# A change to a kernel

A Trainium2 kernel in raw Bass. Each change is traced through the code before it is run; then its result is given, and at the end why.

## The inputs

From the reference program:

~~~python
D_MODEL = 1024
BATCH = 1
SEQ = 512
DEPTH = 2
CTX_LEN = 256
GRID_W = 64
D_MIX = D_MODEL
D_CONV = D_MIX // 2
CONV_WIDTH = 31
H_MLSTM = 4
D_MLSTM = D_MIX - D_CONV
HD_MLSTM = D_MLSTM // H_MLSTM
MLSTM_CHUNK = 64
N_GATES = 4
EVEN_IN = 2 * D_CONV + 4 * D_MLSTM + N_GATES * H_MLSTM
D_POOL = D_MIX // 4
POOL_WINDOWS = (2, 4, 8, 16)
POOL_GROUP = D_POOL // len(POOL_WINDOWS)
HEAD_DIM = 128
N_Q_HEADS = (D_MIX - D_POOL) // HEAD_DIM
N_KV_HEADS = 2
Q_PER_KV = N_Q_HEADS // N_KV_HEADS
D_Q = N_Q_HEADS * HEAD_DIM
D_KV = N_KV_HEADS * HEAD_DIM
ODD_IN = D_POOL + D_Q + 2 * D_KV
Q_BLOCK = 128
ROPE_THETA = 10000.0
D_FF = 256 * ((8 * D_MODEL // 3 + 255) // 256)
FFN_CONV_WIDTH = 3
N_EVEN = (DEPTH + 1) // 2
N_ODD = DEPTH // 2
EPS = 1e-6
ADA_STD = 0.5
kernel_name = 'hybrid_conv_mlstm_pool_gqa_dit_block'
~~~

The reference program's inputs, by name, type and shape:

~~~text
x: float32 [1, 512, 1024]
c: float32 [1, 1024]
ctx: float32 [1, 256, 1024]
c_ctx: float32 [1024]
ada_w: float32 [2, 1024, 6144]
ada_b: float32 [2, 6144]
mix_pre_g: float32 [2, 1024]
mix_post_g: float32 [2, 1024]
ffn_pre_g: float32 [2, 1024]
ffn_post_g: float32 [2, 1024]
ffn_w_in: float32 [2, 1024, 5632]
ffn_conv_w: float32 [2, 3, 2816]
ffn_w_out: float32 [2, 2816, 1024]
even_w_in: float32 [1, 1024, 3088]
even_w_out: float32 [1, 1024, 1024]
conv_dw_w: float32 [1, 31, 512]
conv_ln_g: float32 [1, 512]
conv_ln_b: float32 [1, 512]
mlstm_gate_b: float32 [1, 4, 4]
mlstm_norm_g: float32 [1, 512]
odd_w_in: float32 [1, 1024, 1536]
odd_w_out: float32 [1, 1024, 1024]
pool_w: float32 [1, 4, 64, 64]
pool_scale: float32 [1, 256]
q_norm_g: float32 [1, 128]
k_norm_g: float32 [1, 128]
~~~

## The kernel

This version passes the check below. Parts that the changes do not touch are left out, as marked.

~~~python
from collections import namedtuple
from contextlib import ExitStack
import numpy as np
import concourse.bass as bass
from concourse import mybir
F32 = mybir.dt.float32
F32R = mybir.dt.float32r
ALU = mybir.AluOpType
ACT = mybir.ActivationFunctionType
AX = mybir.AxisListType
P = 128
D = 1024
KD = D // P
LAT = 512
CTX = 256
T = LAT + CTX
NT = T // P
NL = LAT // P
# ... lines 19 to 22 left out
HEADS = 4
HD = 128
GATE_COL = 3072
VW = HD + 1
N_VECTORS = 19
N_Q, N_KV = 6, 2
WINDOWS = (2, 4, 8, 16)
FFN_GROUPS = (8, 8, 6)
SEGS = {T: ((0, LAT), (LAT, T)), LAT: ((0, LAT),)}
HALF = TAPS // 2
# ... lines 33 to 43 left out
        self.eng, self.sem, self.count, self.reg, self.per, self.first = eng, sem, 0, None, 0, 0
    def done(self, ins):
        self.count += 1
        ins.then_inc(self.sem, 1)
        return self.value()
    def value(self):
        return self.count if self.reg is None else self.reg * self.per + self.count
    def wait(self, value=None):
        self.eng.wait_ge(self.sem, self.value() if value is None else value)
    def loop(self, reg, per):
        self.reg, self.per, self.first = reg, per, self.count
# ... lines 55 to 66 left out
        for g, size in enumerate(FFN_GROUPS):
# ... lines 68 to 76 left out
    for name, nt, ktiles in (("out0", NT, KD), ("down00", NT, 8), ("down01", NT, 8), ("down02", NT, 6),
                             ("out1", NL, KD), ("down10", NL, 8), ("down11", NL, 8), ("down12", NL, 6)):
# ... lines 79 to 87 left out
Chunk = namedtuple("Chunk", "vectors seq per_seq cols per_cols")
# ... lines 89 to 93 left out
EVEN = [Chunk((0, 1), q, 0, 4 + q, 0) for q in range(2)]
# ... lines 95 to 103 stand in the diff
        if s < NL:
# ... lines 105 to 113 left out
FIRST_TOUCH = [x[0] for x in TOUCHES]
# ... lines 115 to 121 stand in the diff
    U, G, N_GRANULES = plan()
    TOK = token_stages()
    ctx = ExitStack()
    with ctx:
        used = {}
        def sem(name):
            if name not in used:
                used[name] = ctx.enter_context(nc.semaphore(name))
            return used[name]
        base = (nc.sbuf_base + 31) // 32 * 32
        top = nc.sbuf_usable_end
        at = [base]
        def place(name, shape, dt=F32, offset=None):
            size = int(np.prod(shape[1:])) * (2 if dt == mybir.dt.bfloat16 else 4)
            if offset is None:
                offset = at[0]
                at[0] += (size + 31) // 32 * 32
                assert at[0] <= top, (name, at[0] - top)
            assert offset + size <= top, name
            return nc.alloc_sbuf_tensor_at(name, shape, dt, offset=offset)
        x = place("x", [P, NT, D])
        H0 = at[0]
        h_hi = place("h_hi", [P, KD, T], F32R)
        h_lo = place("h_lo", [P, KD, T], F32R)
        RAW = at[0]
        raw = place("raw", [P, 2, 4, 256])
        W_HI = at[0]
# ... lines 149 to 154 stand in the diff
        vec1 = place("vec1", [P, 84])
# ... lines 156 to 161 left out
        ysq = small[:, 36:48].rearrange("p (j q) -> p j q", q=2)
# ... lines 163 to 172 stand in the diff
        v_tok = place("v_tok", [P, NT, HEADS, VW], offset=A0 + 49152)
        EP0 = A0 + 49152 + 12384
# ... lines 175 to 180 left out
        ln_root = place("ln_root", [P, T], offset=ADA + 2048)
# ... lines 182 to 193 stand in the diff
        SCR = A0 + 73728
# ... lines 195 to 203 left out
        ada_0 = place("ada_0", [P, 6, KD, 2 * P], offset=A0)
# ... lines 205 to 215 stand in the diff
        rope = place("rope", [P, 2, LAT], offset=A0 + 28672)
# ... lines 217 to 230 left out
        acc = ctx.enter_context(nc.psum_tensor("acc", [P, 2, 2, 2 * 512], F32))
# ... lines 232 to 236 left out
        raw_full = [sem("raw_full0"), sem("raw_full1")]
        high, low = sem("w_high"), sem("w_low")
        unit_done = sem("unit_done")
        set_free = [sem("set0_free"), sem("set1_free")]
        ada_full = [sem(f"ada_full{q}") for q in range(4)]
        ada_used, ada_out = sem("ada_used"), sem("ada_out")
        adam_full = [sem("adam_full0"), sem("adam_full1")]
        adam_used = sem("adam_used")
        h_ready, h0_ready = sem("h_ready"), sem("h0_ready")
# ... lines 246 to 250 left out
        xt_full, xt_taken, cols_used, cols_taken = (sem(n) for n in ("xt_full", "xt_taken", "cols_used", "cols_taken"))
        gates_set, gates_out, gates_in = sem("gates_set"), sem("gates_out"), sem("gates_in")
        def psum_free(eng, u, i=0):
            eng.wait_ge(set_free[u % 2], u // 2 + 1 + i)
        def psum_full(eng, u, i=0):
            eng.wait_ge(unit_done, u + 1 + 2 * i)
        def psum_read(eng, u, i=0):
            eng.wait_ge(set_free[u % 2], u // 2 + 2 + i)
# ... lines 259 to 261 left out
        w_even_out = a["even_w_out"][0].rearrange("(k p) n -> p k n", p=P)
        w_odd = a["odd_w_in"][0].rearrange("(k p) n -> p k n", p=P)
        w_odd_out = a["odd_w_out"][0].rearrange("(k p) n -> p k n", p=P)
# ... lines 265 to 270 stand in the diff
            s_ = (U["turned"] + j // 3) % 2
# ... lines 272 to 299 left out
        def granule_used(eng, name, m):
            t = TOK[name]
            a, g = divmod(m, t.half)
            if g < t.half - 1:
                eng.wait_ge(part_used, t.granules + a * (t.half - 1) + g + 1)
            else:
                tiles_full(eng, name, a, t.nt - 1)
# ... lines 307 to 310 left out
        def load(sp, n, src, i=0):
            sp.wait_ge(low, n + 3 + 4 * i)
            kt = src.shape[1]
            sp.dma_start(raw[:, n % 2, 0:kt, :], src).then_inc(raw_full[n % 2], 16)
        def load_unit(sp, n, w, col, i=0):
            for part in range(2):
                load(sp, n + part, w[:, 4 * part:4 * part + 4, bass.ds(col, 256)], i)
        def load_token(sp, name, w, first, k):
            n, half = G[name] + k, TOK[name].half
# ... lines 320 to 326 stand in the diff
                sp.dma_start(ada_w[:, part], w_ada[l][:, 2 * part:2 * part + 2, bass.ds(cols * 512, 512)]
                             ).then_inc(ada_full[part], 16)
        @block.sync
        def _(sp):
# ... lines 331 to 397 left out
            def gates_everywhere(row, dst, streams):
                for s in range(streams):
                    sp.dma_start(dst[:, s, :], g_dram[row + s].partition_broadcast(P)).then_inc(gates_in, 16)
            def load_beside(name, w, first, order):
                seq, l, cols = BESIDE[name]
                for what, k in order:
                    if what == "k":
# ... lines 405 to 418 stand in the diff
                    for j in range(2):
                        load_unit(sp, G["in1"] + 2 * j, w, 256 * j)
                    sp.wait_ge(unit_done, U["in1"])
# ... lines 422 to 497 left out
        def ada_columns(pe, u, i, c, of):
# ... lines 499 to 504 left out
            return last
        def beside_columns(pe, name, e):
            pe.wait_ge(ada_used, 4 * (BESIDE[name][0] + e) + 8)
# ... lines 508 to 514 stand in the diff
            s = u % 2
            psum_free(pe, u, i)
            for part in range(2):
                slot = (n + part) % 4
                pe.wait_ge(low, n + part + 5 + 4 * i)
# ... lines 520 to 533 left out
        def first_products(pe, u, n, rhs, segs, ready, between):
            for e, (t0, t1) in enumerate(segs):
                for x in range(2):
# ... lines 537 to 539 left out
                    for part in range(2):
                        m_ = n + 2 * x + part
                        if not e:
                            pe.wait_ge(low, m_ + 5)
                        if not x and not part:
                            ready(e)
                        for kk in range(4):
# ... lines 547 to 554 stand in the diff
                    between(2 * e + x)
        def turn(pe, name, j):
            q = TOK[name].chain + j
            pe.wait_ge(xn_ready, NT + q + 1)
            if j >= 2:
                pe.wait_ge(t_ready, KD + q - 1)
                pe.wait_ge(t_other, q - 1)
# ... lines 562 to 580 stand in the diff
                        if j >= 2:
                            pe.wait_ge(tile_free, t.tiles + (j - 2 if j < 4 else nt + j - 2) + 1)
                        if j == 1 and name in BESIDE:
                            pe.wait_ge(cols_taken, list(BESIDE).index(name) + 1)
                        for g in range(half):
# ... lines 586 to 590 left out
                            if g == half - 1:
                                last.then_inc(unit_done if j == nt - 1 else tile_full, 1)
# ... lines 593 to 596 left out
# ... lines 597 to 607 stand in the diff
                            pe.wait_ge(cols_taken, list(BESIDE).index(name) + 1)
                        last = step(a, g, j)
                        if g == half - 1:
# ... lines 611 to 618 stand in the diff
                pass
            def transpose(dst, src, rows_=P):
                return nc.tensor.transpose(dst, src, ident[0:rows_, 0:rows_])
# ... lines 622 to 698 left out
            def weigh(hd, q):
                for e, (d, t0, t1) in STEPS[q]:
                    pe.wait_ge(sem("p_ready"), 16 * hd + e + 1)
                    for t in range(t0 // P, t1 // P):
                        b, c = divmod(6 * d + t, 3)
                        dst = acc[:, 0, b // 2, (b % 2) * 512 + c * VW:(b % 2) * 512 + (c + 1) * VW]
                        last = nc.tensor.matmul(dst, probs[e % 4][:, t * P - t0:t * P - t0 + P], v_tok[:, ORDER[q], hd, :],
                                                start=(q, d, t) == FIRST_TOUCH[b], stop=(q, d, t) == LAST_TOUCH[b],
                                                skip_group_check=True)
                    last.then_inc(sem("p_used"), 1)
# ... lines 709 to 719 left out
            for z, (kind, hd, q) in enumerate(ITEMS):
# ... lines 721 to 728 left out
                        pe.wait_ge(sem("merged_ready"), of + 1)
# ... lines 730 to 737 left out
                else:
# ... lines 739 to 748 stand in the diff
                        pe.wait_ge(sem("sums_taken_rev"), hd)
                    weigh(*pending)
                pending = (hd, q) if kind == "S" else None
                if not z:
                    spread_sums(lambda t, t0, t1, c: ln_sq[t][:, t0:t1], 1, lambda t: pe.wait_ge(sem("ln_sq_ready"), t + 1)
                                ).then_inc(sem("ln_var"), 1)
                    psum_free(pe, U["mlstm"] + 1)
# ... lines 756 to 761 stand in the diff
                segs, nt = SEGS[tokens], tokens // P
                for g, off, count, chunks in SEGMENTS[l]:
# ... lines 764 to 775 left out
                    if off + count == FFN_GROUPS[g] // 2:
# ... lines 777 to 783 stand in the diff
# ... lines 784 to 888 left out
        def _(act):
            sa = Steps(act, sem("act_step"))
            mods_flat = mods[:, :, :, :, :].rearrange("p l c k s -> p l (c k) s")
            def take_high(n, i=0):
# ... lines 893 to 899 stand in the diff
# ... lines 900 to 948 left out
            def edge(name, l, comp):
# ... lines 950 to 966 stand in the diff
# ... lines 967 to 975 left out
# ... lines 976 to 984 stand in the diff
# ... lines 985 to 1105 left out
            def conv_silu(first):
                for t in (first, first + 1):
                    act.wait_ge(sem("conv_normed"), t + 1)
                    for (t0, t1), c in conv_segs:
                        last = nc.scalar.activation(conv_u[:, t, c:c + t1 - t0], conv_u[:, t, c:c + t1 - t0], ACT.Silu,
                                                    bias=vec0[:, 84 + t:85 + t], scale=vec0[:, 80 + t:81 + t])
                    sa.done(last)
            def conv_high(t):
                sa.wait()
                for (t0, t1), c in conv_segs:
                    last = nc.scalar.activation(h_hi[:, t, t0:t1], conv_u[:, t, c:c + t1 - t0], ACT.Copy)
                last.then_inc(sem("conv_high"), 1)
            def finish(hd):
                act.wait_ge(sem("h_summed"), hd + 1)
                for j in range(NT):
                    if hd and not j:
                        act.wait_ge(sem("hss_ready"), hd)
                    last = nc.scalar.activation(sq_junk[:, j, :], h_tok[:, j, :], ACT.Square, accum_out=hss[:, 0, j:j + 1])
                last.then_inc(sem("hss_ready"), 1)
                act.wait_ge(sem("hss_recip"), hd + 1)
# ... lines 1126 to 1132 stand in the diff
                for e, (d, t0, t1) in STEPS[q][first:end]:
# ... lines 1134 to 1139 left out
            for kind, hd, q in ITEMS:
                if kind == "S":
# ... lines 1142 to 1144 left out
                    if (hd, q) == (0, 1):
# ... lines 1146 to 1167 stand in the diff
                act.wait_ge(sem("pads_zero"), l + 1)
# ... lines 1169 to 1174 stand in the diff
                            take_ada(1, u, chunks[0], i)
# ... lines 1176 to 1182 stand in the diff
# ... lines 1183 to 1261 left out
        def _(dve):
            sd = Steps(dve, sem("dve_step"))
# ... lines 1264 to 1274 stand in the diff
                        w, scale = ada_w[:, k // 2, k % 2, :], cond[:, k, x_:x_ + 1]
                        if not k:
                            ins = nc.vector.tensor_scalar(of[e], w, scale, None, ALU.mult)
                        else:
                            if k % 2 == 0:
                                dve.wait_ge(ada_used, used(k - 1))
                            else:
                                sd.wait(sd.value() - (nv - 1))
                            ins = nc.vector.scalar_tensor_tensor(of[e], w, scale, of[e], ALU.mult, ALU.add)
                        if k % 2 and e == nv - 1:
                            ins.then_inc(ada_used, 1)
                        else:
                            sd.done(ins)
# ... lines 1288 to 1294 stand in the diff
            def gain_scale(l, comp, col, streams=2):
                for s in range(streams):
                    last = nc.vector.scalar_tensor_tensor(mods[:, l, comp, :, s], mods[:, l, comp, :, s], 1.0,
                                                          (vec1 if l else vec0)[:, col:col + KD], ALU.add, ALU.mult)
                return last
            def gain_gate(l, comp, col, streams=2):
                for s in range(streams):
                    last = vt(mods[:, l, comp, :, s], mods[:, l, comp, :, s], (vec1 if l else vec0)[:, col:col + KD], ALU.mult)
                return last
# ... lines 1304 to 1322 left out
            def summed(name, g, a, j):
# ... lines 1324 to 1333 left out
                else:
                    ins = nc.vector.tensor_copy(dst, src)
                if a and j == t.nt - 1:
# ... lines 1337 to 1363 stand in the diff
                    for m in range(t.half - 1):
# ... lines 1365 to 1370 left out
            def edge(name, l, comp, rows_in):
# ... lines 1372 to 1374 left out
                def normed(j):
                    q = t.chain + j
                    dve.wait_ge(x_new, q + 1)
# ... lines 1378 to 1388 stand in the diff
                    for j in range(nt):
# ... lines 1390 to 1396 stand in the diff
                            normed(j - 1)
# ... lines 1398 to 1420 left out
                if not mixer:
# ... lines 1422 to 1429 stand in the diff
            nc.vector.memset(ones[:, :], 1.0).then_inc(sem("ones_set"), 1)
# ... lines 1431 to 1548 left out
            def conv_normed(t):
# ... lines 1550 to 1554 left out
                last.then_inc(sem("conv_normed"), 1)
            def conv_low(t):
                dve.wait_ge(sem("conv_high"), t + 1)
                for (t0, t1), c in conv_segs:
                    last = vt(h_lo[:, t, t0:t1], conv_u[:, t, c:c + t1 - t0], h_hi[:, t, t0:t1].bitcast(F32), ALU.subtract)
# ... lines 1560 to 1566 stand in the diff
            def weighted(z, hd, q, first, end):
                nonlocal masked
                for e, (d, t0, t1) in STEPS[q][first:end]:
# ... lines 1570 to 1577 left out
                    nc.vector.scalar_tensor_tensor(p_, acc[:, 1, z % 2, t0:t1], scale, p_, ALU.mult, ALU.mult
# ... lines 1579 to 1584 stand in the diff
                                                           gcols[:, 2 + d, :, hd + 4 * d].rearrange("p (b c) -> p b c", b=2),
                                                           ALU.mult, ALU.max))
                sd.wait()
                vt(den[:, 1, 2:4, :], sums[1], den[:, 0, 2:4, :], ALU.max).then_inc(sem("den_read"), 1)
# ... lines 1589 to 1594 left out
                    dve.wait_ge(sem("merged_ready"), hd)
                nc.vector.tensor_tensor(h_tok[:, :, :].rearrange("p (b c) t -> p b c t", b=2), head_sums_of(0),
                                        w_[:, 0:NT].rearrange("p (b c) -> p b c", b=2).unsqueeze(3).to_broadcast([P, 2, 3, HD]),
                                        ALU.mult).then_inc(sem("sums_taken_fwd"), 1)
            def reverse_sums(hd):
                dve.wait_ge(sem("sums_taken_rev"), hd + 1)
                dve.wait_ge(sem("sums_taken_fwd"), hd + 1)
                for t in range(NT):
# ... lines 1603 to 1628 stand in the diff
                    conv_inverse(256 * (q - 2))
                if (hd, q) == (0, 1):
                    unit_low(28)
# ... lines 1632 to 1660 stand in the diff
                    last = nc.vector.memset(gpad[:, :, c:c + 1], 0.0)
                last.then_inc(sem("pads_zero"), 1)
                for g, off, count, chunks in SEGMENTS[l]:
                    tile, pair = sum(FFN_GROUPS[:g]) + 2 * off, FT // 2 * l + sum(FFN_GROUPS[:g]) // 2 + off
                    with turns(dve, count) as i:
                        sd.loop(i, 5 + 4 * len(chunks or ()))
                        u, n = U[f"up{l}{g}"] + 2 * off, G[f"up{l}{g}"] + 4 * off
                        if chunks:
# ... lines 1669 to 1674 stand in the diff
# ... lines 1675 to 1677 left out
                                for (t0, t1), c0 in segs:
# ... lines 1679 to 1682 left out
                                    else:
                                        ins = nc.vector.tensor_scalar(dst, src, c, None, ALU.mult)
                                if w == 2 and m:
# ... lines 1686 to 1692 stand in the diff
                        if chunks:
                            dve.wait_ge(ada_out, TAKEN[chunks] + 2 + 2 * i)
                        k = bass.ds(2 * i + 2 * off, 2)
                        hid_ = hid[:, k, 0:tokens]
                        vt(hid_, hid_, acc[:, u % 2, :, 0:tokens], ALU.mult).then_inc(set_free[u % 2], 1)
# ... lines 1698 to 1791 left out
            def head_low(hd):
                dve.wait_ge(sem("o_high"), hd + 1)
                c = (hd % 2) * 512
                vt(h_lo[:, 2 + hd, 0:LAT], acc[:, 1, 1, c:c + 512], h_hi[:, 2 + hd, 0:LAT].bitcast(F32), ALU.subtract
                   ).then_inc(h_ready, 1)
# ... lines 1797 to 1878 left out
# ... lines 1879 to 1885 stand in the diff
# ... lines 1886 to 1891 left out
~~~

## The check

Each version is built for the chip and then run in the instruction-level simulator with its race detector on. The run must end, and the outputs must be finite and agree with the reference within bounds. A version can fail by a data race, a semaphore race, a deadlock, NaN or inf, wrong values, a read of memory that it has not written, or a refusal by the build. The simulator fills memory that was never written with NaN and refuses most reads of bytes that still belong to an earlier tile.

## Change 1, to the kernel above

~~~diff
--- before.py
+++ after.py
@@ -95,9 +95,12 @@
 TAKEN = {FIRST: 2, SECOND: 8, THIRD: 10, FOURTH: 16}
 BESIDE = {"out0": (2, 0, 8), "down00": (10, 0, 10)}
 SEGMENTS = (((0, 0, 1, None), (0, 1, 3, FIRST), (1, 0, 1, SECOND), (1, 1, 3, THIRD), (2, 0, 1, FOURTH), (2, 1, 2, None)),
-            tuple((g, 0, size // 2, None) for g, size in enumerate(FFN_GROUPS)))
+            ((0, 0, 1, None), (0, 1, FFN_GROUPS[0] // 2 - 1, None))
+            + tuple((g, 0, size // 2, None) for g, size in enumerate(FFN_GROUPS) if g))
 TokenStage = namedtuple("TokenStage", "nt half edge tiles granules sums squares chain")
 ORDER = (4, 5, 0, 1, 2, 3)
+def pair_of(name, g):
+    return PAIRS[name][g] if name in PAIRS else g
 def mlstm_steps():
     steps, e = [], 0
     for s in ORDER:
@@ -115,7 +118,7 @@
 LAST_TOUCH = [x[-1] for x in TOUCHES]
 ITEMS = [("S", 0, q) for q in range(6)]
 ITEMS += [("X", h - 1, 0) if q == "X" else ("S", h, q) for h in range(1, HEADS) for q in (0, 1, 2, "X", 3, 4, 5)]
-ITEMS += [("X", HEADS - 1, 0)]
+PAIRS = {"out0": (2, 0, 1, 3)}
 ADA_PARTS = {(0, 4): (0, 1), (0, 5): (2, 3)}
 ADA_PARTS |= {(h, 2): (0, 1, 2, 3) for h in (1, 2, 3)}
 def build(nc, a, out):
@@ -149,6 +152,8 @@
         w_hi = place("w_hi", [P, 4, 4, 256], F32R)
         W_LO = at[0]
         w_lo = place("w_lo", [P, 4, 4, 256], F32R)
+        W_EDGE = at[0]
+        w_edge = place("w_edge", [P, 2, 4, 256], F32R)
         ident = place("ident", [P, P])
         ones = place("ones", [P, P])
         vec0 = place("vec0", [P, 92])
@@ -163,10 +168,9 @@
         xsq, eps, gate_b, mark = small[:, 48:54], small[:, 54:55], small[:, 55:57], small[:, 57:69]
         ADA = at[0]
         ada_w = place("ada_w", [P, 4, 2, 512])
-        ada_acc = place("ada_acc", [P, 512])
         A0 = at[0]
         ARENA = top // 32 * 32 - A0
-        assert ARENA >= 83960, ARENA
+        assert ARENA >= 84000, ARENA
         qkov = place("qkov", [P, 16, T], offset=A0)
         negM = place("negM", [P, 2, 2, T], offset=A0 + 8 * T * 4)
         sig_b = place("sig_b", [P, 4, T], offset=A0 + 8 * T * 4)
@@ -182,12 +186,13 @@
         probs_3 = place("probs_3", [P, LAT], offset=U0 + 4 * U_LEN * 4)
         probs = [probs_012[:, 0, :], probs_012[:, 1, :], probs_012[:, 2, :], probs_3[:, :]]
         h_rev = place("h_rev", [P, NT, P], offset=A0 + 4 * T * 4)
-        h_tok = place("h_tok", [P, NT, P], offset=ADA + 5120)
-        merged = place("merged", [P, T], offset=ADA + 8192)
-        sq_junk = place("sq_junk", [P, NT, P], offset=ADA + 11264)
-        gcols = place("gcols", [P, 4, NT, 8], offset=ADA)
-        den = place("den", [P, 2, 4, 3], offset=ADA + 1024)
-        hss = place("hss", [P, 2, NT], offset=ADA + 1280)
+        h_tok = place("h_tok", [P, NT, P], offset=W_EDGE + 1024)
+        merged = [place(f"merged{hd}", [P, T], offset=H0 + (KD + 4 + hd) * T * 4) for hd in range(HEADS)]
+        sq_junk = place("sq_junk", [P, NT, P], offset=W_EDGE + 4096)
+        gcols = place("gcols", [P, 4, NT, 8], offset=W_EDGE)
+        den = place("den", [P, 2, 4, 3], offset=W_EDGE + 768)
+        hss = place("hss", [P, 2, NT], offset=W_EDGE + 896)
+        ada_s = place("ada_s", [P, 2, 2, 512], offset=A0 + 24576)
         hid_hi = place("hid_hi", [P, 8, T], F32R, offset=A0)
         hid_lo = place("hid_lo", [P, 8, T], F32R, offset=A0 + 24576)
         y = place("y", [P, NT, D], offset=A0 + 49152)
@@ -205,11 +210,13 @@
         xT = place("xT", [P, KD, T], offset=A0 + 49152)
         vrows = place("vrows", [P, 6, P], offset=W_LO + 3 * 4096)
         ada_m = place("ada_m", [P, 2, 4, 256], offset=RAW)
-        ada_c = place("ada_c", [P, 3, 512], offset=A0 + 36864)
-        ada_d = place("ada_d", [P, 512], offset=SCR + 8192)
+        ada_c = place("ada_c", [P, 4, 512], offset=A0 + 36864)
+        ada_acc = place("ada_acc", [P, 512], offset=SCR + 6176)
+        ada_d = place("ada_d", [P, 512], offset=SCR + 8224)
         ada_r = place("ada_r", [P, 512], offset=SCR + 8192)
-        sums_even = [[ada_acc[:, :], ada_c[:, 0, :]], [ada_c[:, 1, :], ada_c[:, 2, :]]]
+        sums_even = [[ada_c[:, 2 * q + e, :] for e in range(2)] for q in range(2)]
         sums_of = [ada_acc[:, :], ada_d[:, :]]
+        sums_beside = {"out0": [[ada_s[:, e, x_, :] for x_ in range(2)] for e in range(2)], "down00": [sums_of, sums_of]}
         inb = place("inb", [P, 8, LAT], offset=A0)
         kT = place("kT", [P, N_KV, T], offset=A0 + 16384)
         v1 = place("v1", [P, NT, N_KV * HD], offset=A0 + 22528)
@@ -265,6 +272,9 @@
         w_ffn_in = [a["ffn_w_in"][l].rearrange("(k p) n -> p k n", p=P) for l in range(2)]
         w_ffn_out = [a["ffn_w_out"][l].rearrange("(k p) n -> p k n", p=P) for l in range(2)]
         w_ada = [a["ada_w"][l].rearrange("(k p) n -> p k n", p=P) for l in range(2)]
+        early = {G["up00"], G["in1"] + 1, G["up10"]}
+        def w_of(n):
+            return (w_edge[:, 0], w_edge[:, 1]) if n in early else (w_hi[:, n % 4], w_lo[:, n % 4])
         def bank(s_, m, h):
             return acc[:, s_, m, 512 * h:512 * h + 512]
         def v_bank(j):
@@ -320,7 +330,8 @@
             a, g = divmod(k, half)
             sp.wait_ge(low, n + 3)
             sp.dma_start(raw[:, n % 2].rearrange("p (k a) c -> p k (a c)", k=2),
-                         w[:, first + 2 * g:first + 2 * g + 2, 512 * a:512 * a + 512]).then_inc(raw_full[n % 2], 16)
+                         w[:, first + 2 * pair_of(name, g):first + 2 * pair_of(name, g) + 2, 512 * a:512 * a + 512]
+                         ).then_inc(raw_full[n % 2], 16)
         def load_ada(sp, seq, l, cols, i=0, per=0):
             for part in range(4):
                 sp.wait_ge(ada_used, 4 * seq + part + 1 + 4 * per * i)
@@ -405,14 +416,16 @@
                         load_token(sp, name, w, first, k)
                     else:
                         load_ada(sp, seq + k, l, cols + k)
+            sp.wait_ge(sem("conv_normed"), 4)
+            load_beside("out0", w_even_out, 0, (("c", 0),))
             sp.wait_ge(adam_used, 8)
             load_beside("out0", w_even_out, 0, (("k", 4), ("k", 5)))
             sp.wait_ge(gates_set, 1)
             gate_rows(0, 0, 2, 2)
-            load_beside("out0", w_even_out, 0, (("c", 0), ("c", 1), ("k", 6)))
+            load_beside("out0", w_even_out, 0, (("c", 1),))
             sp.wait_ge(gates_out, 32)
             gates_everywhere(0, gates[0], 2)
-            load_beside("out0", w_even_out, 0, (("k", 7),))
+            load_beside("out0", w_even_out, 0, (("k", 6), ("k", 7)))
             for l in range(2):
                 if l:
                     w = w_odd
@@ -508,7 +521,8 @@
             for q in range(4):
                 for x_ in range(2):
                     at_ = 8 * e + 2 * q + x_
-                    last = nc.tensor.matmul(bank(1 - U[name] % 2, 1, 0)[:, at_:at_ + 1], sums_of[x_][:, q * P:(q + 1) * P],
+                    last = nc.tensor.matmul(bank(1 - U[name] % 2, 1, 0)[:, at_:at_ + 1],
+                                            sums_beside[name][e][x_][:, q * P:(q + 1) * P],
                                             ones[:, 0:1], start=True, stop=True)
             last.then_inc(cols_used, 1)
         def product(pe, u, n, rhs, ready, segs=SEGS[T], i=0, ada=None, of=None, halves=(0, 1), amid=None):
@@ -547,8 +561,8 @@
                             k = 4 * part + kk
                             for m in range(2):
                                 c = slice(m * P, (m + 1) * P)
-                                for q, (w, x_) in enumerate(((w_hi, rhs[0]), (w_hi, rhs[1]), (w_lo, rhs[0]))):
-                                    last = nc.tensor.matmul(acc[:, s, m, t0:t1], w[:, m_ % 4, kk, c], x_[:, k, t0:t1],
+                                for q, (w, x_) in enumerate(((0, rhs[0]), (0, rhs[1]), (1, rhs[0]))):
+                                    last = nc.tensor.matmul(acc[:, s, m, t0:t1], w_of(m_)[w][:, kk, c], x_[:, k, t0:t1],
                                                             start=(k == 0 and q == 0), stop=(k == KD - 1 and q == 2))
                     if e == len(segs) - 1:
                         last.then_inc(unit_done, 1)
@@ -562,19 +576,20 @@
             for k in range(KD):
                 last = nc.tensor.transpose(turned_bank(name, j, k), xn[j % 2][:, k * P:(k + 1) * P], ident[:, :])
             last.then_inc(turned, 1)
-        def token_products(pe, name, lhs, ready):
+        def token_products(pe, name, lhs, ready, freed=None, amid=None):
             t, d, n = TOK[name], U[name], G[name]
             nt, half = t.nt, t.half
             def step(a, g, j):
                 m_ = n + a * half + g
                 for kk in range(2):
-                    k = 2 * g + kk
+                    k = 2 * pair_of(name, g) + kk
                     for q, (w, x_) in enumerate(((w_hi, lhs[0]), (w_lo, lhs[0]), (w_hi, lhs[1]))):
                         last = nc.tensor.matmul(tile_bank(name, a, j), x_[:, k, j * P:(j + 1) * P],
                                                 w[:, m_ % 4, 2 * kk:2 * kk + 2, :].rearrange("p a c -> p (a c)"),
-                                                start=(k == 0 and q == 0), stop=(k == 2 * half - 1 and q == 2))
+                                                start=(g == 0 and kk == 0 and q == 0), stop=(g == half - 1 and kk == 1 and q == 2))
                 return last
-            psum_free(pe, d)
+            if not freed:
+                psum_free(pe, d)
             for a in range(2):
                 if a and t.edge:
                     for j in range(nt):
@@ -597,11 +612,14 @@
                     continue
                 for g in range(half):
                     pe.wait_ge(low, n + a * half + g + 5)
-                    ready(2 * g)
-                    ready(2 * g + 1)
+                    ready(2 * pair_of(name, g))
+                    ready(2 * pair_of(name, g) + 1)
                     for j in range(nt):
                         if not g and not a and j == 4 or not g and a and not j:
-                            psum_read(pe, d - 1)
+                            if freed:
+                                freed()
+                            else:
+                                psum_read(pe, d - 1)
                         if not g and a and j >= 2:
                             pe.wait_ge(tile_free, t.tiles + j - 1)
                         if not g and a and j == 1 and name in BESIDE:
@@ -611,8 +629,10 @@
                             last.then_inc(unit_done if a and j == nt - 1 else tile_full, 1)
                     if g < half - 1:
                         last.then_inc(part_used, 1)
-                    if not a and g % 2 and name in BESIDE:
-                        beside_columns(pe, name, g // 2)
+                    if amid and g == 1:
+                        amid()
+                    if not a and name in BESIDE and (g % 2 if not freed else g >= 2):
+                        beside_columns(pe, name, g - 2 if freed else g // 2)
         @block.tensor
         def _(pe):
             def always(k):
@@ -739,10 +759,7 @@
                     pe.wait_ge(sem("hn_ready"), hd + 1)
                     for j in range(NT):
                         last = transpose(acc[:, 1, z % 2, j * P:(j + 1) * P], h_tok[:, j, :])
-                if z < len(ITEMS) - 1:
-                    last.then_inc(sem("slot_full"), 1)
-                else:
-                    last.then_inc(unit_done, 2)
+                last.then_inc(sem("slot_full"), 1)
                 if pending:
                     if pending[1] == 0 and hd:
                         pe.wait_ge(sem("sums_taken_fwd"), hd)
@@ -756,6 +773,15 @@
                 if kind == "S":
                     for part in ADA_PARTS.get((hd, q), ()):
                         ada_part(hd, part)
+            weigh(*pending)
+            def sums_out():
+                pe.wait_ge(sem("sums_taken_fwd"), HEADS)
+                pe.wait_ge(sem("sums_taken_rev"), HEADS)
+            def last_turned():
+                pe.wait_ge(sem("hn_ready"), HEADS)
+                for j in range(NT):
+                    last = transpose(bank(0, j // 3, 0)[:, (j % 3) * P:(j % 3 + 1) * P], h_tok[:, j, :])
+                last.then_inc(unit_done, 2)
             def tile_wait(name, e):
                 pe.wait_ge(h_tile, TOK[name].chain + 2 * e + 2)
             def ffn(l, edge, tokens):
@@ -777,7 +803,8 @@
                         hid0 = sum(FFN_GROUPS[:g]) // 2 + FT // 2 * l
                         token_products(pe, f"down{l}{g}", (hid_hi, hid_lo),
                                        lambda k: pe.wait_ge(sem("hid_ready"), hid0 + k // 2 + 1))
-            token_products(pe, "out0", h, lambda k: pe.wait_ge(sem("conv_low") if k < 4 else h_ready, k % 4 + 1))
+            token_products(pe, "out0", h, lambda k: pe.wait_ge(sem("conv_low") if k < 4 else h_ready, k % 4 + 1),
+                           freed=sums_out, amid=last_turned)
             ffn(0, "out0", T)
             first_products(pe, U["in1"], G["in1"], h, [(0, 256), (256, 512)], lambda e: tile_wait("down02", e),
                            lambda e: turn(pe, "down02", NT - 2 + e) if e < 2 else None)
@@ -893,7 +920,8 @@
                 if n >= N_GRANULES:
                     return
                 act.wait_ge(raw_full[n % 2], loaded(n, i))
-                nc.scalar.activation(w_hi[:, n % 4], raw[:, n % 2], ACT.Copy).then_inc(high, 1)
+                dst = w_of(n)[0]
+                nc.scalar.activation(dst, raw[:, n % 2], ACT.Copy).then_inc(high, 1)
             def unit_high(n, i=0):
                 take_high(n, i)
                 take_high(n + 1, i)
@@ -950,17 +978,19 @@
                 t, n = TOK[name], G[name]
                 nt, half, on = t.nt, t.half, name != "down12"
                 behind = 1 if name[:3] == "out" else 2
-                for g in range(half - 1):
+                for g in range(name == "out0", half - 1):
                     granule_used(act, name, g)
                     take_high(n + g + 4)
                 for j in range(nt):
                     y_squares(name, 0, j)
                 granule_used(act, name, half - 1)
                 take_high(n + half + 3)
+                if on:
+                    take_high(n + half + 4)
                 act.wait_ge(y_eps, EDGES.index(name) + 1)
                 for j in range(nt):
                     if j == nt - 1 and on:
-                        for g in range(2):
+                        for g in range(1, half - 1):
                             granule_used(act, name, half + g)
                             take_high(n + half + g + 4)
                     y_squares(name, 1, j)
@@ -976,9 +1006,8 @@
                     if j >= behind:
                         tile_high(name, j - behind)
                 if on:
-                    for g in range(2, half):
-                        granule_used(act, name, half + g)
-                        take_high(n + half + g + 4)
+                    granule_used(act, name, 2 * half - 1)
+                    take_high(n + 2 * half + 3)
                     for j in range(nt - behind, nt):
                         tile_half(name, j, l, comp)
                         tile_high(name, j)
@@ -1126,7 +1155,7 @@
                 nc.scalar.activation(hss[:, 1, :], hss[:, 1, :], ACT.Sqrt).then_inc(sem("hss_root"), 1)
             def head_out(hd):
                 act.wait_ge(sem("merged_ready"), hd + 1)
-                nc.scalar.activation(h_hi[:, 4 + hd, :], merged[:, :], ACT.Copy).then_inc(sem("mix_high"), 1)
+                nc.scalar.activation(h_hi[:, 4 + hd, :], merged[hd][:, :], ACT.Copy).then_inc(sem("mix_high"), 1)
             def exps(hd, q, first, end):
                 if q == 0 and not first:
                     act.wait_ge(sem(f"m_in{hd % 2}"), 16 * (hd // 2 + 1))
@@ -1146,22 +1175,25 @@
                         unit_high(G["o"] + 4)
                     if q == 1 and hd:
                         finish(hd - 1)
-                        if hd >= 2:
-                            conv_silu(2 * hd - 4)
                     if q == 3 and hd:
                         head_out(hd - 1)
-                    if hd >= 2 and q in (2, 3):
-                        conv_high(2 * hd - 6 + q)
                     if q == 5:
                         if hd < HEADS - 1:
                             exps(hd + 1, 0, 0, 2)
+                        else:
+                            conv_silu(0)
                         act.wait_ge(sem("den_read"), hd + 1)
                         nc.scalar.activation(h_rev[:, :, :].rearrange("p (b c) t -> p b c t", b=2), head_sums_of(1), ACT.Copy
                                              ).then_inc(sem("sums_taken_rev"), 1)
-                        if hd == HEADS - 1:
-                            finish(hd)
-                elif hd == HEADS - 1:
-                    head_out(hd)
+            conv_high(0)
+            conv_high(1)
+            finish(HEADS - 1)
+            conv_silu(2)
+            conv_high(2)
+            conv_high(3)
+            granule_used(act, "out0", 0)
+            take_high(G["out0"] + 4)
+            head_out(HEADS - 1)
             def ffn(l, tokens):
                 segs = SEGS[tokens]
                 first_pair = FT // 2 * l
@@ -1169,6 +1201,8 @@
                 for g, off, count, chunks in SEGMENTS[l]:
                     with turns(act, count) as i:
                         u, n, pair = U[f"up{l}{g}"] + 2 * off, G[f"up{l}{g}"] + 4 * off, first_pair + sum(FFN_GROUPS[:g]) // 2 + off
+                        if n in early:
+                            take_high(n + 4)
                         psum_full(act, u, i)
                         act.wait_ge(sem("ffn_conv"), pair + 1 + i)
                         if chunks:
@@ -1176,7 +1210,9 @@
                         for (t0, t1), c in zip(segs, (G_LAT, G_CTX)):
                             last = nc.scalar.activation(gpad[:, :, c:c + t1 - t0], acc[:, u % 2, :, t0:t1], ACT.Copy)
                         last.then_inc(set_free[u % 2], 1)
-                        unit_high(n + 4, i)
+                        if n not in early:
+                            take_high(n + 4, i)
+                        take_high(n + 5, i)
                         u, n = u + 1, n + 2
                         act.wait_ge(sem("ffn_conv"), pair + 2 + i)
                         k = bass.ds(2 * i + 2 * off, 2)
@@ -1264,11 +1300,11 @@
             mods_flat = mods[:, :, :, :, :].rearrange("p l c k s -> p l (c k) s")
             def vt(out_, in0, in1, op):
                 return nc.vector.tensor_tensor(out_, in0, in1, op)
-            def ada_sums(c, of, i=0):
+            def ada_sums(c, of, i=0, first=0, end=KD):
                 seq, nv = c.seq, len(c.vectors)
                 def used(k):
                     return 4 * seq + 5 + k // 2 + 4 * c.per_seq * i
-                for k in range(KD):
+                for k in range(first, end):
                     if k % 2 == 0:
                         dve.wait_ge(ada_full[k // 2], 16 * (seq + 1) + 16 * c.per_seq * i)
                     for e, x_ in enumerate(c.vectors):
@@ -1288,7 +1324,8 @@
             def take_low(n, i=0):
                 if n < N_GRANULES:
                     dve.wait_ge(high, n + 1 + 4 * i)
-                    vt(w_lo[:, n % 4], raw[:, n % 2], w_hi[:, n % 4].bitcast(F32), ALU.subtract).then_inc(low, 1)
+                    hi, lo = w_of(n)
+                    vt(lo, raw[:, n % 2], hi.bitcast(F32), ALU.subtract).then_inc(low, 1)
             def unit_low(n, i=0):
                 take_low(n, i)
                 take_low(n + 1, i)
@@ -1337,27 +1374,28 @@
                     ins.then_inc(set_free[U[name] % 2], 1)
                 else:
                     ins.then_inc(tile_free, 1)
+            def beside_taken(name):
+                seq, l, cols = BESIDE[name]
+                of = list(BESIDE).index(name)
+                dve.wait_ge(cols_used, 2 * of + 2)
+                k = slice(4 * cols, 4 * cols + 8)
+                vt(mods_flat[:, l, k, :], bank(1 - U[name] % 2, 1, 0)[:, 0:16].rearrange("p (t s) -> p t s", s=2),
+                   (vec1 if l else vec0)[:, k].unsqueeze(2).to_broadcast([P, 8, 2]), ALU.add).then_inc(cols_taken, 1)
+                dve.wait_ge(cols_taken, of + 1)
+                if name == "out0":
+                    gain_scale(0, 4, 64)
+                else:
+                    gain_gate(0, 5, 72).then_inc(gates_set, 1)
             def first_half(name, g):
                 t, n = TOK[name], G[name]
-                if name in BESIDE:
-                    seq, l, cols = BESIDE[name]
-                    of = list(BESIDE).index(name)
                 for m in range(t.half - 1):
                     if name in BESIDE and m % 2 == 0:
                         if m:
-                            dve.wait_ge(cols_used, 2 * of + 1)
-                        ada_sums(Chunk((0, 1), seq + m // 2, 0, 0, 0), sums_of)
+                            dve.wait_ge(cols_used, 2 * list(BESIDE).index(name) + 1)
+                        ada_sums(Chunk((0, 1), BESIDE[name][0] + m // 2, 0, 0, 0), sums_of)
                     take_low(n + m + 4)
                 if name in BESIDE:
-                    dve.wait_ge(cols_used, 2 * of + 2)
-                    k = slice(4 * cols, 4 * cols + 8)
-                    vt(mods_flat[:, l, k, :], bank(1 - U[name] % 2, 1, 0)[:, 0:16].rearrange("p (t s) -> p t s", s=2),
-                       (vec1 if l else vec0)[:, k].unsqueeze(2).to_broadcast([P, 8, 2]), ALU.add).then_inc(cols_taken, 1)
-                    dve.wait_ge(cols_taken, of + 1)
-                    if name == "out0":
-                        gain_scale(0, 4, 64)
-                    else:
-                        gain_gate(0, 5, 72).then_inc(gates_set, 1)
+                    beside_taken(name)
             def token_part(name, g, a):
                 t, n = TOK[name], G[name]
                 if a:
@@ -1378,11 +1416,14 @@
                     if j >= 2:
                         dve.wait_ge(turned, q - 1)
                     x_normed(j, NT + q)
-                first_half(name, 2)
+                if name != "out0":
+                    first_half(name, 2)
                 dve.wait_ge(gates_in, rows_in)
                 for j in range(nt):
                     summed(name, 2, 0, j)
                 take_low(n + half + 3)
+                if on:
+                    take_low(n + half + 4)
                 dve.wait_ge(y_square, t.squares + nt)
                 nc.vector.tensor_scalar(ysq[:, 0:nt, 0], ysq[:, 0:nt, 0], EPS, None, ALU.add).then_inc(y_eps, 1)
                 if not mixer:
@@ -1390,7 +1431,8 @@
                         vt(y[:, j, 0:512], y[:, j, 0:512], gates[idx][:, stream(j), 0:512], ALU.mult)
                 for j in range(nt):
                     if j == nt - 1 and on:
-                        unit_low(n + half + 4)
+                        for m in range(1, half - 1):
+                            take_low(n + half + m + 4)
                     summed(name, 2, 1, j)
                     if on and not mixer:
                         if j:
@@ -1422,8 +1464,7 @@
                     nc.vector.memset(poolw[:, :, :], 0.0).then_inc(sem("poolw_zero"), 1)
                     normed(nt - 1)
                     tile_low(name, nt - 3)
-                for m in range(2, half):
-                    take_low(n + half + m + 4)
+                take_low(n + 2 * half + 3)
                 for j in range(nt - (1 if mixer else 2), nt):
                     tile_half(name, j, l, comp)
                     tile_low(name, j)
@@ -1560,7 +1601,7 @@
                 last.then_inc(sem("conv_low"), 1)
             def head_low(hd):
                 dve.wait_ge(sem("mix_high"), hd + 1)
-                vt(h_lo[:, 4 + hd, :], merged[:, :], h_hi[:, 4 + hd, :].bitcast(F32), ALU.subtract).then_inc(h_ready, 1)
+                vt(h_lo[:, 4 + hd, :], merged[hd][:, :], h_hi[:, 4 + hd, :].bitcast(F32), ALU.subtract).then_inc(h_ready, 1)
             scale = float(HD) ** -0.5
             masked = 0
             w_ = den[:, 1].rearrange("p b c -> p (b c)")
@@ -1579,6 +1620,11 @@
                                                    ).then_inc(sem("p_ready"), 1)
             def forward_sums(hd):
                 dve.wait_ge(sem("p_used"), 16 * (hd + 1))
+                if hd == HEADS - 1:
+                    dve.wait_ge(adam_used, 8)
+                    dve.wait_ge(ada_out, 2)
+                    sd.done(vt(mods_flat[:, 0, 24:32, :], acc[:, 0, 1, 944:960].rearrange("p (t s) -> p t s", s=2),
+                               vec0[:, 24:32].unsqueeze(2).to_broadcast([P, 8, 2]), ALU.add))
                 sums = [acc[:, 0, d, :].rearrange("p (b x) -> p b x", b=2)[:, :, HD:3 * VW:VW] for d in range(2)]
                 for d in (1, 0):
                     sd.done(nc.vector.scalar_tensor_tensor(den[:, 0, 2 * d:2 * d + 2, :], sums[d], -1.0,
@@ -1603,26 +1649,22 @@
                     last = nc.vector.scalar_tensor_tensor(h_tok[:, t, :], h_rev[:, t, :], w_[:, 6 + t:7 + t], h_tok[:, t, :],
                                                           ALU.mult, ALU.add)
                 last.then_inc(sem("h_summed"), 1)
-            def head_normed(hd):
+            def head_inverse(hd):
                 dve.wait_ge(sem("hss_ready"), hd + 1)
                 sd.done(nc.vector.tensor_scalar(hss[:, 1, :], hss[:, 0, :], 1.0 / HD, EPS, ALU.mult, ALU.add))
                 sd.wait()
                 nc.vector.reciprocal(hss[:, 1, :], hss[:, 1, :]).then_inc(sem("hss_recip"), 1)
+            def head_normed(hd):
                 dve.wait_ge(sem("hss_root"), hd + 1)
                 vt(h_tok[:, :, :], h_tok[:, :, :], hss[:, 1, :].unsqueeze(2).to_broadcast([P, NT, P]), ALU.mult
                    ).then_inc(sem("hn_ready"), 1)
+            beside = [Chunk((0, 1), BESIDE["out0"][0] + e, 0, 0, 0) for e in range(2)]
+            sums_e = sums_beside["out0"]
             for z, (kind, hd, q) in enumerate(ITEMS):
-                if z < len(ITEMS) - 1:
-                    dve.wait_ge(sem("slot_full"), z + 1)
-                else:
-                    psum_full(dve, U["mlstm"] + 1)
+                dve.wait_ge(sem("slot_full"), z + 1)
                 if kind == "X":
-                    if hd:
-                        dve.wait_ge(h_ready, hd)
-                    nc.vector.scalar_tensor_tensor(merged[:, :], acc[:, 1, z % 2, 0:T], vec0[:, 88 + hd:89 + hd],
+                    nc.vector.scalar_tensor_tensor(merged[hd][:, :], acc[:, 1, z % 2, 0:T], vec0[:, 88 + hd:89 + hd],
                                                    qkov[:, 12 + hd, :], ALU.mult, ALU.mult).then_inc(sem("merged_ready"), 1)
-                    if hd == HEADS - 1:
-                        head_low(hd)
                     continue
                 weighted(z, hd, q, 2 if hd and not q else 0, 4)
                 if hd == 0 and q in (2, 3, 4):
@@ -1632,29 +1674,44 @@
                 if q == 0 and hd:
                     reverse_sums(hd - 1)
                 if q == 1 and hd:
+                    head_inverse(hd - 1)
                     head_normed(hd - 1)
                 if hd == 1 and q in (2, 3, 4, 5):
                     conv_normed(q - 2)
                 if hd and q == 4:
                     head_low(hd - 1)
-                if hd >= 2 and q in (3, 4):
-                    conv_low(2 * hd - 7 + q)
+                if hd == HEADS - 1 and q in (3, 4):
+                    ada_sums(beside[0], sums_e[0], first=q - 3, end=q - 2)
                 if q == 5:
                     if hd < HEADS - 1:
                         dve.wait_ge(sem("slot_full"), z + 2)
                         weighted(z + 1, hd + 1, 0, 0, 2)
                     forward_sums(hd)
-                    if hd == HEADS - 1:
-                        reverse_sums(hd)
-                        head_normed(hd)
-            dve.wait_ge(sem("merged_ready"), HEADS)
-            dve.wait_ge(adam_used, 8)
-            dve.wait_ge(ada_out, 2)
-            vt(mods_flat[:, 0, 24:32, :], acc[:, 0, 1, 944:960].rearrange("p (t s) -> p t s", s=2),
-               vec0[:, 24:32].unsqueeze(2).to_broadcast([P, 8, 2]), ALU.add)
+            last = HEADS - 1
             gain_gate(0, 2, 56).then_inc(gates_set, 1)
+            reverse_sums(last)
+            conv_low(0)
+            conv_low(1)
+            head_inverse(last)
+            ada_sums(beside[0], sums_e[0], first=2, end=4)
+            head_normed(last)
+            ada_sums(beside[0], sums_e[0], first=4, end=6)
+            conv_low(2)
+            conv_low(3)
+            take_low(G["out0"] + 4)
+            ada_sums(beside[0], sums_e[0], first=6)
+            psum_full(dve, U["mlstm"] + 1)
+            nc.vector.scalar_tensor_tensor(merged[last][:, :].rearrange("p (m t) -> p m t", m=2), acc[:, 0, :, 0:T // 2],
+                                           vec0[:, 88 + last:89 + last], qkov[:, 12 + last, :].rearrange("p (m t) -> p m t", m=2),
+                                           ALU.mult, ALU.mult).then_inc(sem("merged_ready"), 1)
+            ada_sums(beside[1], sums_e[1], end=2)
+            head_low(last)
+            take_low(G["out0"] + 5)
             nc.vector.tensor_copy(mark[:, 3:4], ident[:, 0:1]).then_inc(set_free[0], 1)
             nc.vector.tensor_copy(mark[:, 4:5], ident[:, 0:1]).then_inc(set_free[1], 1)
+            ada_sums(beside[1], sums_e[1], first=2)
+            take_low(G["out0"] + 6)
+            beside_taken("out0")
             def ffn(l, tokens):
                 segs = tuple(zip(SEGS[tokens], (G_LAT, G_CTX)))
                 for c in (0, LAT + 1, T + 2):
@@ -1669,6 +1726,8 @@
                             dve.wait_ge(unit_done, u + 2 * i)
                             for e in range(2):
                                 ada_sums(chunks[e], sums_of[e:], i)
+                        if n in early:
+                            take_low(n + 4)
                         psum_read(dve, u, i)
                         for w in range(3):
                             for m in range(2):
@@ -1686,7 +1745,9 @@
                                     ins.then_inc(sem("ffn_conv"), 1)
                                 else:
                                     sd.done(ins)
-                        unit_low(n + 4, i)
+                        if n not in early:
+                            take_low(n + 4, i)
+                        take_low(n + 5, i)
                         u, n = u + 1, n + 2
                         psum_full(dve, u, i)
                         dve.wait_ge(sem("ffn_silu"), pair + 1 + i)
@@ -1879,7 +1940,7 @@
 def kernel(**inputs):
     import concourse.bacc as bacc
     from concourse.bass_utils import run_bass_kernel_spmd
-    nc = bacc.Bacc("TRN2", target_bir_lowering=False, num_devices=1, dynamic_dma_scratch_size=8192)
+    nc = bacc.Bacc("TRN2", target_bir_lowering=False, num_devices=1, dynamic_dma_scratch_size=1024)
     arrays, a = {}, {}
     for name, x in [(n, inputs[n]) for n in _INS] + list(constants().items()):
         x = np.ascontiguousarray(x)
~~~

### Trace

1. Hunks in order.
- Layer 1 SEGMENTS splits off its first pair. `pair_of` and `PAIRS["out0"] = (2, 0, 1, 3)` reorder out0's granules. The last X item leaves ITEMS.
- SBUF: `w_edge` (8192 B) is new. `ada_acc` leaves the fixed area for SCR+6176. `h_tok`, `sq_junk`, `gcols`, `den` and `hss` move into W_EDGE, `merged[hd]` moves onto `h_lo` tile 4+hd, and `ada_s` goes at A0+24576. `ada_c` grows to 4 rows and `ada_d` moves to SCR+8224.
- `w_of` and `early` redirect three granules. `load_token` uses `pair_of`. The SP queue loads "c" 0 earlier, behind `conv_normed` 4.
- `beside_columns` reads `sums_beside`. `token_products` gains `freed` and `amid`, and out0's columns come after g = 2 and g = 3.
- PE: `last_turned` writes `bank(0, j // 3, 0)` and increments `unit_done` by 2.
- ACT: conv_silu, conv_high and finish(3) are regrouped, and edge takes some granules at new points.
- DVE: `ada_sums` can run part of its range, `beside_taken` is split out, and the mLSTM tail is rewritten.
- The DMA scratch argument goes from 8192 to 1024.

2. Space. Is there room? The fixed area grows by 8192 − 2048 = 6144 B. The scratch argument falls by 7168, so if it counts bytes per partition, ARENA gains about 1024 B, against an assertion raised by 40. The highest arena end is SCR+8224+2048 = A0+73728+10272 = A0+84000, equal to the assertion. In W_EDGE, gcols ends at 768, den at 864, hss at 944, h_tok spans 1024..4096 and sq_junk 4096..7168, all inside 8192. No overlap is found.

3. `merged[hd]` at H0+(8+4+hd)·3072 is exactly `h_lo[:, 4+hd]`. `head_low` reads it and writes it elementwise at the same addresses. merged[0] is first written at the X item after (1,2), behind `slot_full`, which PE raises after the o products of head 0. The order holds.

4. `ada_s` covers A0+24576..32768, and negM covers A0+24576..36864. Does a live negM row get overwritten? From the `m_in{hd % 2}` semaphores, each half of negM takes 6144 B for one parity. Row e = 0 ends at 28672, inside the even half, last used by head 2. It is first written at hd 3, q 3, after DVE consumed head 2's weights. Row e = 1 reaches 32768, into head 3's half, and is written only after the final `psum_full`. This closes.

5. Partial `ada_sums`. At hd 3, q = 3 runs k = 0 and q = 4 runs k = 1. For k = 1 the wait is `sd.wait(sd.value() - (nv - 1))`; any sd steps in between only make it stronger. For k = 2, `used(1)` = 8+5+0 = 13, reached by k = 1. After k = 7, `used(7)` = 16. No fault.

6. Granule flow for deadlock. `take_low(G+4)` needs ACT's `take_high(G+4)`, which needs `granule_used(out0, 0)`. PE's g = 0 is pair 2 (k 4, 5), needing `h_ready` 2, and `freed()` needs both sums_taken at 4. DVE raises the fwd count in forward_sums(3), and ACT raises the rev count at hd 3, q = 5. Load k = 6 waits for `low` G+9, which is granule G+4. SP's `gates_set` 1 comes from `gain_gate(0, 2)`, before `take_low(G+4)` in DVE order. `beside_taken` needs `cols_used` 2, from g = 3, which needs `h_ready` 4 from head_low(3), earlier in DVE order. No cycle appears.

7. PSUM at the start of out0. The sums lie in acc[:, 0] and the scores in acc[:, 1]. `freed` guards j = 4, the first tile outside the set of U["out0"], so out0's own set is 1 and the other is set 0. Tiles 0..3 in set 1 follow `weigh`, whose `p_ready` 64 implies that DVE read every score. The body of `tile_bank` is left out, so the banks of tiles 4 and 5 cannot be checked against `last_turned`.

8. The beside columns. With U["out0"] odd, `bank(1 - U[name] % 2, 1, 0)[:, at_:at_ + 1]` is bank(0, 1, 0), columns 0..7 for e = 0. `last_turned` puts j = 3..5 in `bank(0, 1, 0)`, columns 0..383. DVE reads both h = 0 banks: `acc[:, 0, :, 0:T // 2]`. So e = 0 overwrites columns that the merged read still needs. What holds PE back?

9. PE order from there: at the end of g = 1, `amid()` transposes and raises `unit_done`. Then g = 2 waits for `low` G+7, true long before, and for `ready(2)` and `ready(3)`, which are `conv_low` 3 and 4. After its products comes `beside_columns(pe, name, 0)`, whose only wait is `ada_used` ≥ 4·2+8 = 16.

10. DVE order: conv_low(2), conv_low(3), `take_low(G["out0"] + 4)`, `ada_sums(beside[0], sums_e[0], first=6)`, which brings `ada_used` to 16, and only then `psum_full(dve, U["mlstm"] + 1)` and the read of acc[:, 0, :, 0:384]. Every value that PE waits for before the column matmuls is raised before that read. Nothing from the read, or from anything after it, reaches PE until `h_ready` 4 at g = 3. The read and the write of bank (0, 1, 0) are unordered.

11. Could timing hide it? The g = 2 products are 6 tiles × 6 matmuls of 512 columns, so DVE would usually finish its read first. That is elapsed time and not an order. The Trainium skill on PSUM says engines on one bank and quadrant must be kept apart by semaphores, with reads against a TensorE write included. A detector that follows semaphores sees no edge.

12. Other places. The e = 1 columns wait for `ada_used` 20, raised after the merged read, and also follow `h_ready` 4, so they are ordered. The a = 1 tiles follow g = 3 and therefore the read. `ada_acc` at SCR+6176 is first written in the FIRST chunk behind `dve.wait_ge(unit_done, u + 2 * i)`. `ada_c` rows are used long before head tiles 12..14 hold live gates, as far as the printed lines show.

13. Weighing. Space, granule flow and aliasing close on the printed lines. The one open fault is the e = 0 column matmul into bank (0, 1, 0) against DVE's read of the last head's transposes, missing its order on every schedule. The values would probably come out right, so the forecast is a data race report rather than wrong values.

Verdict before the run: it fails with a data race (chance of passing: 17 in 100).

### Result

The version failed with a data race.

~~~text
PsumBankConflict: PSUM bank conflict (core 0): PE WRITE(acc) and the earlier DVE READ(acc) both use PSUM bank 2, partitions 0-31, and nothing orders them: the earlier instruction is DVE instruction #439 and engine PE is only synchronized with DVE instructions through #438.
Prior Instruction I-10637 : DVE TensorScalarPtr wait:S[unit_done]>=21 out=[dt.float32@merged3_84_set:[[768, 128], [1, 768]]] in=[dt.float32@acc_set:[[4096, 128], [1024, 2], [1, 384]], dt.float32@vec0_58_set+91:[[92, 128], [1, 1]], dt.float32@qkov_66_set+11520:[[12288, 128], [1, 768]]] op0=AluOpType.mult reverse0=False op1=AluOpType.mult reverse1=False apply_transpose=False is_tensor_scalar_addr=False is_scalar_tensor_tensor=True is_tensor_tensor_scan=False negate_second_output=False  update:S[merged_ready]++1
Current Instruction I-2971 :  PE Matmult wait:S[ada_used]>=16 out=[dt.float32@acc_set+1024:[[4096, 128], [1, 1]]] in=[dt.float32@ones_57_set:[[128, 128], [1, 1]], dt.float32@ada_s_89_set:[[2048, 128], [1, 128]]] start_tensor_calc=True stop_tensor_calc=True tile_size=(128, 128) tile_position=(0, 0) 
~~~

## Trying a fix

Steps 8 to 10 found this. DVE #439 is the `merged3` read behind `unit_done` 21; PE's column write at `acc`+1024 is `bank(0, 1, 0)`, bank 2, behind `ada_used` 16 only, a count reached by #438. PE must wait for `merged_ready` 4, which the read itself raises.

~~~diff
--- before.py
+++ after.py
@@ -519,4 +519,6 @@
         def beside_columns(pe, name, e):
             pe.wait_ge(ada_used, 4 * (BESIDE[name][0] + e) + 8)
+            if name == "out0":
+                pe.wait_ge(sem("merged_ready"), HEADS)
             for q in range(4):
                 for x_ in range(2):
~~~

Three X items and the tail raise `merged_ready` to 4, the last time by the read of banks 0 and 2, so the columns are ordered after it. That read needs `unit_done` from `amid`, the loads and `take_low(G["out0"] + 4)`, and nothing from PE after g = 1, so no cycle arises. No space changes. The remaining risk is a later fault behind this one: the body of `tile_bank`, the early granules or the moved buffers, which rest partly on left-out lines. Chance of passing: 72 in 100.

The patched version passed the check.

The pass confirms that the added wait orders PE's e = 0 columns after DVE's read and that no cycle arises; the patched version was not run on a chip. It cures the fault. For e = 1 the wait adds nothing. "PE must wait for `merged_ready` 4" is too strong: `h_ready` 4, raised later by `head_low(last)`, would order them too.

## Why change 1 failed

The rule that decides, stated by the Trainium skill's PSUM page, is that two engines on one bank and quadrant must be ordered, even at different columns. Here PE also writes columns 0..7 of `bank(0, 1, 0)`, which are among the columns that DVE reads, so a write that landed wholly before the read would replace its data as well. Before the change `psum_free(pe, d)` and `psum_read(pe, d - 1)` held out0 behind `set_free`, raised after the merged read; `freed` replaced both. On a chip an overlap would raise `PSUM_COLLISION` and spoil reads; whether they overlap in time was not run.

The trace in hindsight. Steps 8 to 10 decided it, and the message bears them out, with the odd U["out0"] included. Step 3's "after the o products of head 0" and step 4's split of negM by parity rested on left-out lines, as did step 9's "true long before" and step 12's "used long before". Step 11's "DVE would usually finish its read first" is a timing guess, not run. Step 7 left the banks of tiles 4 and 5 open; the patched version's pass supports their order in the simulator, and likewise the aliases of steps 3 and 4.

To carry over. When a general PSUM-free wait is replaced by narrower ones, list every later write to those banks and check that the writer first waits for an increment raised by the last access of each other engine to the bank, or ordered after it, not one raised just before it.
